# A change to a kernel

A Trainium2 kernel in raw Bass. Each change is traced through the code before it is run; then its result is given, and at the end why.

## The inputs

From the reference program:

~~~python
D_MODEL = 1024
BATCH = 1
SEQ = 256
DEPTH = 1
DEC_BATCH = 8
DEC_SEQ = 4
PAST_LEN = 1024
PAGE_SIZE = 128
M_HEADS = 4
M_DH = D_MODEL // 8
M_WIDTH = M_HEADS * M_DH
M_CHUNK = 64
A_HEADS = 8
A_KV = 2
A_HPG = A_HEADS // A_KV
A_DH = 64
A_WIDTH = A_HEADS * A_DH
CMP_STRIDE = 16
CMP_LEN = 2 * CMP_STRIDE
SEL_LEN = 64
N_SEL = 16
WINDOW = 512
Q_BLOCK = 128
SEL_Q_BLOCK = 64
ROPE_THETA = 500000.0
ROT_DIM = A_DH // 4
ATT_SCALE = A_DH ** -0.5
N_EXPERTS = 32
TOP_K = 4
D_EXPERT = D_MODEL
SWIGLU_LIMIT = 7.0
SWIGLU_ALPHA = 1.702
MOE_BLOCK = 128
EPS = 1e-6
IN_SIZES = (M_WIDTH, M_WIDTH, M_WIDTH, M_WIDTH, M_HEADS, M_HEADS, A_WIDTH, 6 * A_KV * A_DH, 3 * A_HEADS, D_MODEL, D_MODEL)
N_IN = 4 * M_WIDTH + 2 * M_HEADS + A_WIDTH + 6 * A_KV * A_DH + 3 * A_HEADS + 2 * D_MODEL
F_GATE_OFF = 4 * M_WIDTH + M_HEADS
kernel_name = 'hybrid_mlstm_nsa_moe_adaln_step'
~~~

The reference program's inputs, by name, type and shape:

~~~text
x_prompt: float32 [1, 256, 1024]
x_sample: float32 [8, 4, 1024]
cache_nsa_kv: float32 [1, 80, 128, 4, 2, 64]
state_win_kv: float32 [1, 8, 512, 2, 2, 64]
state_mlstm_C: float32 [1, 8, 4, 128, 128]
state_mlstm_n: float32 [1, 8, 4, 128]
state_mlstm_m: float32 [1, 8, 4]
page_table: int32 [8, 8]
c_prompt: float32 [1, 1024]
c_sample: float32 [8, 1024]
w_ada: float32 [1, 1024, 6144]
b_ada: float32 [1, 6144]
g_mix: float32 [1, 1024]
g_ffn: float32 [1, 1024]
w_in: float32 [1, 1024, 5408]
b_in: float32 [1, 5408]
q_norm_g: float32 [1, 64]
k_norm_g: float32 [1, 3, 64]
cmp_pe_k: float32 [1, 32, 64]
cmp_pe_v: float32 [1, 32, 64]
cmp_w_k: float32 [1, 32, 64, 64]
cmp_w_v: float32 [1, 32, 64, 64]
w_up_m: float32 [1, 512, 1024]
w_up_a: float32 [1, 512, 1024]
w_out: float32 [1, 1024, 1024]
w_router: float32 [1, 1024, 32]
b_router: float32 [1, 32]
w_gu: float32 [1, 32, 1024, 2048]
b_gu: float32 [1, 32, 2048]
w_dn: float32 [1, 32, 1024, 1024]
b_dn: float32 [1, 32, 1024]
~~~

## The kernel

This version passes the check below. Parts that the changes do not touch are left out, as marked.

~~~python
import numpy as np
import concourse.bass as bass
from concourse import mybir
from contextlib import ExitStack
F32 = mybir.dt.float32
BF16 = mybir.dt.bfloat16
I32 = mybir.dt.int32
U32 = mybir.dt.uint32
ALU = mybir.AluOpType
ACT = mybir.ActivationFunctionType
AX = mybir.AxisListType
P = 128
# ... lines 13 to 33 left out
ROW_CHUNKS = [(1024, 512, 0), (2048, 512, 512), (2560, 512, 1024), (3072, 288, 1536)]
# ... lines 35 to 40 left out
def constants():
    t = {}
    i = np.arange(P)
    t["ident"] = np.eye(P)
# ... lines 45 to 108 left out
class Steps:
    def __init__(self, eng, own, sem):
        self.eng, self.own, self.sem, self.count = eng, own, sem, {}
    def __call__(self, ins, name=None):
        name = name or self.own
        self.count[name] = self.count.get(name, 0) + 1
        ins.then_inc(self.sem(name), 1)
        self.eng.wait_ge(self.sem(name), self.count[name])
def program(nc, a, outs):
    _, CC = constants()
    ncols = max(e for _, e in CC.values())
# ... lines 120 to 122 left out
    with ctx:
        def sb(name, shape, dt=F32):
            return ctx.enter_context(nc.sbuf_tensor(name, shape, dt))
        names = {}
        def sem(name):
            if name not in names:
                names[name] = ctx.enter_context(nc.semaphore(name))
            return names[name]
        mod_dram = nc.dram_tensor("mod_rows", [1 + DB * DT, 6 * D], F32).ap()
        gate_dram = nc.dram_tensor("branch_gates", [DB * DT, AH * 3], F32).ap()
        C = sb("const_tables", [P, ncols])
# ... lines 134 to 136 left out
        def K(name, rows=P, lo=0, hi=None):
            b, e = CC[name]
            return C[0:rows, b + lo:(b + hi if hi is not None else e)]
# ... lines 140 to 171 left out
        bank_s = [ctx.enter_context(nc.psum_tensor(f"bank_s{n}", [P, 512], F32)) for n in range(4)]
        tags = {"v": [], "s": [], "v_taken": [], "s_taken": []}
        cur = {}
        def fill(pe, ring, tag):
# ... lines 176 to 179 left out
            return (bank_v if ring == "v" else bank_s)[n % 4]
        def filled(ring, ins):
            ins.then_inc(sem(f"{ring}_filled"), 1)
        def drain(eng, ring, tag):
# ... lines 184 to 187 left out
            return (bank_v if ring == "v" else bank_s)[n % 4]
# ... lines 189 to 243 left out
        gi, gf, gb, ga_, gM, gnd, gml = (take(NTOK) for _ in range(7))
# ... lines 245 to 359 left out
        ident = K("ident")
# ... lines 361 to 370 left out
        first = [(crow[0:1, :], A["c_prompt"]), (crow[1:9, :], A["c_sample"]), (C[:, 0:NEAR], A["tables"][:, 0:NEAR])]
# ... lines 372 to 383 left out
        further = [(C[:, NEAR:], A["tables"][:, NEAR:])]
# ... lines 385 to 439 left out
        at[0] = 41000
        bias3 = take(3 * D, dt=BF16)
        assert at[0] <= gT.offset
        at[0] = gT.offset + 8 * NTOK
        over_e = take(OVER, dt=I32)
        over_n = take(2, dt=I32)
        ohx = take(NBLK + 1)
        bfi = take(OVER)
        after_small = at[0]
        NE = 6
        eslots = [arena[:, n * WORDS:(n + 1) * WORDS] for n in range(NE)]
        at[0] = NE * WORDS
        xr = take(512)
        xT = take(8, CAP)
        gbuf = take(512)
        sgb = take(512)
        ub = take(512)
        assert at[0] <= h2.offset, at[0]
        at[0] = after_small
        actT = take(4, 2 * CAP)
        yb = take(512)
        oh = take(3, CAP)
        goh = take(3, 2 * CAP)
        GT = take(NTOK)
        bsel_gu = take(CAP, dt=BF16)
        bsel_dn = take(CAP, dt=BF16)
        ohb = take(3, CAP, dt=BF16)
        assert at[0] <= ARENA, at[0]
        at[0] = gT.offset
        first_parts = take(3, D, dt=BF16)
        assert at[0] <= gT.offset + 8 * NTOK
        at[0] = scale2.offset + D
        second_parts = take(3, D, dt=BF16)
        sample_parts = take(D, dt=BF16)
        assert at[0] <= shift2.offset + D
        rests = [squares, arena[:, gbuf.offset:gbuf.offset + D], x[:, 2, :]]
        sample_mid = ub.bitcast(BF16)
        cb = arena[:, scale2.offset:scale2.offset + D].rearrange("p (a b) -> p a b", a=2)
        fin = arena[:, scale2.offset:scale2.offset + 3 * D].rearrange("p (a b) -> p a b", a=3)
        ROUNDS_OVER = -(-NTOK // CAP) - 1
        def ebank(k):
            return (bank_v + bank_s)[k]
        block = ctx.enter_context(nc.Block())
        def pe_late(pe, mm, tr, col_chunk, used):
            w = weights(pe, ("up_a", 0))
            for m in range(8):
                b = fill(pe, "v", ("up_a", m))
                for t in range(4):
                    last = mm(b[:, 0:NTOK], w[:, t, m * P:(m + 1) * P], oT[:, t, :], t == 0, t == 3)
                filled("v", last)
            used(("up_a", 0), "v")
            pe.wait_ge(sem("merged_ready"), 8)
            def out_half(i, half):
                o, n = TILES[i]
                w = weights(pe, ("out", half))
                b = fill(pe, "v", ("mix", half, i))
                for t in range(8):
                    if i < 2:
                        last = mm(b[0:n, :], merged[:, t, o:o + n], w[:, t, :], t == 0, t == 7)
                    else:
                        for j in range(4):
                            last = mm(b[32 * j:32 * j + n, 0:P], merged[:, t, o:o + n], w[:, t, j * P:(j + 1) * P], t == 0, t == 7)
                filled("v", last)
                used(("out", half), "v")
            def turn_rows(k, half):
                i = ORDER[k]
                n = TILES[i][1]
                pe.wait_ge(sem("h2_rows"), 2 * k + half + 1)
                b = fill(pe, "s", ("h2T", i, half))
                for j in range(4):
                    last = tr(b[:, j * n:(j + 1) * n], h2[0:n, i, (4 * half + j) * P:(4 * half + j + 1) * P])
                filled("s", last)
            def route(k, half):
                i = ORDER[k]
                o, n = TILES[i]
                if half == 0:
                    cur["router"] = fill(pe, "v", ("router", i))
                b = cur["router"]
                after(pe, "s", ("h2T", i, half))
                for t in range(4 * half, 4 * half + 4):
# ... lines 520 to 531 stand in the diff
                out_half(i, 0)
            out_half(2, 1)
            out_half(0, 1)
            pe.wait_ge(sem("router_loaded"), 32)
            turn_rows(0, 0)
            turn_rows(0, 1)
            route(0, 0)
            route(0, 1)
            out_half(1, 1)
            turn_rows(1, 0)
            turn_rows(1, 1)
# ... lines 543 to 554 stand in the diff
            def first_gather():
                pe.wait_ge(sem("spread_ready"), 1)
                for i, (o, n) in enumerate(TILES):
                    for half in range(2):
                        last = mm(beside(5, half), oh[0:n, i, :], h2[0:n, i, half * 512:(half + 1) * 512], i == 0, i == 2)
                last.then_inc(sem("rows_filled"), 1)
            def gather(count):
                pe.wait_ge(sem("spread_ready"), count)
                pe.wait_ge(sem("parts_ready"), 3)
                for i, parts in enumerate((first_parts, second_parts)):
                    for k in range(3):
                        for half in range(2):
                            mm(beside(5, half), ohb[:, i, :], parts[:, k, half * 512:(half + 1) * 512], (i, k) == (0, 0), False)
                for half in range(2):
                    last = mm(beside(5, half), ohb[0:96, 2, :], sample_parts[0:96, half * 512:(half + 1) * 512], False, True)
                last.then_inc(sem("rows_filled"), 1)
            def turn(bank, rows, per):
                for j in range(4):
                    c = j // per * per * P + j % per
                    last = tr(ebank(bank)[:, j * P:(j + 1) * P], rows[:, c:c + (P - 1) * per + 1:per])
                return last
            def combine(bank, i):
                o, n = TILES[i]
                if i == 2:
                    for p0, half, c0 in SAMPLE_QUARTERS:
                        hp = slice(half * CAP, (half + 1) * CAP)
                        last = mm(ebank(bank)[p0:p0 + 32, 0:256], GT[hp, o:o + n], yb[hp, c0:c0 + 256], True, True)
                    return last
                for half in range(2):
                    hp = slice(half * CAP, (half + 1) * CAP)
                    last = mm(ebank(bank + half)[0:n, :], GT[hp, o:o + n], yb[hp, :], True, True)
                return last
            def pe_block(e):
                pe.wait_ge(sem("rows_turned"), e + 1)
                pe.wait_ge(sem("gu_bias_ready"), e + 1)
                pe.wait_ge(sem("gu_drained"), e + 1)
                for q in range(2):
                    for c in range(2):
                        b0 = q * D + c * 512
                        mm(beside(q, c), bsel_gu[0:96, :], bias3[0:96, b0:b0 + 512], True, False)
                for k in range(4):
                    pe.wait_ge(sem(f"expert_weights_{k}"), 16 * e + 16)
                    w = W[k].rearrange("p (t n) -> p t n", t=2)
                    for t, q in ((0, 0), (0, 1), (1, 0), (1, 1)) if k < 3 else ((0, 0), (1, 0), (0, 1), (1, 1)):
                        for c in range(2):
                            last = mm(beside(q, c), xT[:, 2 * k + t, :], w[:, t, q * D + c * 512:q * D + (c + 1) * 512], False, k == 3 and t == 1)
                        if (k, t, q) == (3, 1, 0):
                            last.then_inc(sem("gate_filled"), 1)
                    last.then_inc(sem("gu_filled"), 1)
                pe.wait_ge(sem("rows_copied"), e + 1)
                gather(e + 2)
                pe.wait_ge(sem("y_drained"), e + 1)
                pe.wait_ge(sem("dn_bias_ready"), e + 1)
                for half in range(2):
                    b0 = 2 * D + half * 512
                    mm(beside(4, half), bsel_dn[0:96, :], bias3[0:96, b0:b0 + 512], True, False)
                pe.wait_ge(sem("spread_turned"), e + 1)
                pe.wait_ge(sem("sum_drained"), 3 * e + 1)
                pe.sem_inc(sem("sum_seen"), 1)
                combine(2, 2).then_inc(sem("sum_filled"), 1)
                pe.wait_ge(sem("act_ready"), e + 1)
                turn(6, ub, 4).then_inc(sem("act_turning"), 1)
                pe.wait_ge(sem("rows_copied"), e + 2)
                turn(7, xr, 2).then_inc(sem("rows_turning"), 1)
                pe.wait_ge(sem("act_turned"), e + 1)
                for c in range(2):
                    if c == 1:
                        pe.wait_ge(sem("gated_ready"), e + 1)
                        for i, (o, n) in enumerate(TILES):
                            last = tr(ebank(6)[:, o:o + n], goh[0:n, i, :])
                        last.then_inc(sem("spread_turning"), 1)
                    pe.wait_ge(sem(f"expert_weights_{4 + c}"), 16 * e + 16)
                    w = W[4 + c].rearrange("p (t n) -> p t n", t=4)
                    for j in range(4):
                        for half in range(2):
                            last = mm(beside(4, half), actT[:, j, c * CAP:(c + 1) * CAP], w[:, j, half * 512:half * 512 + 512],
                                      False, c == 1 and j == 3)
                        if c == 0 and j % 2:
                            i = j // 2
                            pe.wait_ge(sem("sum_drained"), 3 * e + i + 2)
                            combine(2, i).then_inc(sem("sum_filled"), 1)
                    last.then_inc(sem("dn_filled"), 1)
            pe.wait_ge(sem("bias_placed"), 16 * 9)
            first_gather()
            b = fill(pe, "v", "count")
# ... lines 640 to 647 stand in the diff
            pe.sem_inc(sem("sum_seen"), 1)
            pe.wait_ge(sem("y_gated"), 1)
            for i in range(2):
                o, n = TILES[i]
                for half in range(2):
                    hp = slice(half * CAP, (half + 1) * CAP)
                    mm(ebank(2 * i + half)[0:n, :], GT[hp, o:o + n], ub[hp, :], True, True).then_inc(sem("tail_filled"), 1)
            pe.wait_ge(sem("y_drained"), done + 1)
            pe.sem_inc(sem("sum_seen"), 1)
            combine(5, 2).then_inc(sem("tail_filled"), 1)
            barrier(pe, "pe")
        def turned_groups(r, part):
            if r == 0:
                return ([(0, 1), (1, 1), (0, 0), (1, 0)], [(2, 0), (2, 1)], [(3, 0), (3, 1)])[part]
            return ([(0, 1), (1, 1), (2, 1), (0, 0), (1, 0)], [(2, 0)], [(3, 0), (3, 1)])[part]
        def rounds(turn, near, compress, norm, rows, score, pick, spans, recent, recent_out, select, between):
            def front(r, done):
                if r == 0:
                    between(done)
                    turn(r, 1)
                else:
                    turn(r, 1)
                    between(done)
                turn(r, 2)
                between(done)
                compress(r, 0)
                compress(r, 1)
                norm(r)
                near(r)
                rows(r)
            turn(0, 0)
            front(0, 0)
            for r in range(4):
                score(r)
                pick(r)
                between(r)
                spans(r)
                recent(r)
                if r < 3:
                    turn(r + 1, 0)
                else:
                    between(r)
                recent_out(r)
                select(r)
                if r < 3:
                    between(r)
                    front(r + 1, r)
                else:
                    between(r)
                    between(r)
        def blocks(eng, body, first=0):
            with eng.Fori(first, NEXP) as e:
                body(e)
            n = eng.value_load(over_n[0:1, 0:1], min_val=0, max_val=OVER)
            with eng.If(n > 0):
                with eng.Fori(NEXP, NEXP + n) as e:
                    body(e)
            return NEXP + n
        def ve_late(ve, v, got, copy, tt, ts, stt, red, recip):
            VD, add, mul, sub, mx, mn = "v_drained", ALU.add, ALU.mult, ALU.subtract, ALU.max, ALU.min
            for t_ in (EL, slot_of_tok, gate_of_tok):
                v(ve.memset(t_.rearrange("p a b -> p (a b)"), 0.0))
            for m in range(8):
                b = got(("up_a", m))
                tt(gT[:, 8 + m, :], b[:, 0:NTOK], gT[:, 8 + m, :], mul, VD)
                tt(merged[:, m, :], gT[:, m, :], gT[:, 8 + m, :], add, "merged_ready")
            def bias_part(k):
                copy(bparts[0:96, k, :], brow[0:96, :], "bias_parts" if k == 2 else None)
                if k < 2:
                    tt(brow[0:96, :], brow[0:96, :], bparts[0:96, k, :], sub)
            ve.wait_ge(sem("x_again"), 48)
            ve.wait_ge(sem("gate1_rows"), 32)
            ve.wait_ge(sem("scale2_rows"), 64)
            def residual(i, half):
                o, n = TILES[i]
                hs = slice(half * 512, half * 512 + 512)
                b = got(("mix", half, i))
                if i < 2:
                    tt(mixed[0:n, :], b[0:n, :], gate1[0:n, 0, hs], mul, VD)
                else:
# ... lines 728 to 798 left out
            b = got("count")
# ... lines 800 to 912 left out
        def se_late(se, act, got):
            SD = "s_drained"
# ... lines 915 to 944 left out
            def rows_copy(count):
                se.wait_ge(sem("rows_filled"), count)
                se.activation(xr[:, :], ebank(5)[:, :], ACT.Copy).then_inc(sem("rows_copied"), 1)
            def rows_turned(count):
                se.wait_ge(sem("rows_turning"), count)
                se.activation(xT.rearrange("p (h j) s -> p j h s", h=2), ebank(7).rearrange("p (j h s) -> p j h s", j=4, h=2),
                              ACT.Copy).then_inc(sem("rows_turned"), 1)
# ... lines 952 to 1061 left out
        def _(pe):
            def mm(out, l, r, first, last):
                return pe.matmul(out, l, r, start=first, stop=last)
            def tr(out, in_):
                n = in_.shape[0]
                return pe.transpose(out, in_, ident[0:n, 0:n])
# ... lines 1068 to 1144 left out
            def gate_groups(count):
                for _ in range(count):
# ... lines 1147 to 1349 left out
            def turn(r, part):
                tv = rows_of(r)
                for m2, kind in turned_groups(r, part):
                    pe.wait_ge(sem(f"cache_rows_{r % 2}_{m2}"), 32 * (r // 2 + 1))
                    ring = "vs"[kind]
                    b = fill(pe, ring, ("cT", r, kind, m2))
                    for g in range(2):
                        for q in range(2):
                            for par in range(2):
                                c = kind * P + g * DH
                                last = mm(b[par * DH:(par + 1) * DH, (2 * g + q) * P:(2 * g + q + 1) * P],
                                          tv[2 * m2 + q][:, par, c:c + DH], ident, True, True)
# ... lines 1362 to 1404 left out
            def up(r, count):
                if r < 3:
                    return
                for _ in range(count):
# ... lines 1409 to 1507 left out
        def _(ve):
# ... lines 1509 to 1546 left out
            def row_chunk(c):
                _, w_, zc = ROW_CHUNKS[c]
# ... lines 1549 to 1583 left out
            def roots(n, heads):
                red(rs8[0:n, 0:heads], sq[0:n, 0:heads * DH].rearrange("p (h d) -> p h d", d=DH), add, "norm_sum")
                ve.wait_ge(sem("norm_root"), v.count["norm_sum"])
# ... lines 1587 to 1741 left out
            for h in range(MH):
# ... lines 1743 to 1747 left out
                tt(WT[:, hb, 0:256], C[:, CC["causal_t"][0]:CC["zeros_t"][1]], b[:, 0:256], sub)
# ... lines 1749 to 1805 left out
            def masked(u):
# ... lines 1807 to 1811 left out
                tt(s3, b[:, 0:2 * nk].rearrange("p (h n) -> p h n", h=2),
                   C[:, m0:m0 + nk].unsqueeze(1).to_broadcast([P, 2, nk]), add, VD)
# ... lines 1814 to 1920 left out
            def up(r, count):
                if r == 3:
                    for _ in range(count):
# ... lines 1924 to 1957 left out
        def _(se):
# ... lines 1959 to 1963 left out
            SD = "s_drained"
# ... lines 1965 to 1989 left out
            def gate_groups(count):
                for _ in range(count):
# ... lines 1992 to 2152 left out
        def _(pool):
# ... lines 2154 to 2156 left out
            def cache_rows(r):
                for m in range(8):
                    pool.indirect_dma_start(out=pts[r % 2][:, m, :], out_offset=None, in_=rows,
                                            in_offset=bass.IndirectOffsetOnAxis(idx_u[:, 8 * r + m:8 * r + m + 1], 0)
                                            ).then_inc(sem(f"cache_rows_{r % 2}_{m // 2}"), 16)
# ... lines 2162 to 2222 left out
        def _(sp):
# ... lines 2224 to 2288 left out
def kernel(**inputs):
# ... lines 2290 to 2299 left out
    return tuple(r.results[0]["out_" + name] for _, name in _OUTS)
~~~

## The check

Each version is built for the chip and then run in the instruction-level simulator with its race detector on. The run must end, and the outputs must be finite and agree with the reference within bounds. A version can fail by a data race, a semaphore race, a deadlock, NaN or inf, wrong values, a read of memory that it has not written, or a refusal by the build. The simulator fills memory that was never written with NaN and refuses most reads of bytes that still belong to an earlier tile.

## Change 1, to the kernel above

~~~diff
--- before.py
+++ after.py
@@ -520,12 +520,23 @@
                     last = mm(b[0:n, 0:NEXP], h2T[:, t, o:o + n], wr[:, t, :], t == 0, t == 7)
                 if half == 1:
                     filled("v", last)
+            def unread(count):
+                n = len(tags["s"])
+                pe.wait_ge(sem("s_drained"), n - 3)
+                for _ in range(count):
+                    mm(bank_s[n % 4][:, :], ident, C[:, 0:512], True, True)
+            def unread_last(count):
+                pe.wait_ge(sem("s_drained"), len(tags["s"]))
+                for _ in range(count):
+                    mm(bank_s[2][:, :], ident, C[:, 0:512], True, True)
             def place(k):
                 i = ORDER[k]
                 n = TILES[i][1]
                 b = fill(pe, "v", ("place", i))
                 for j in ORDER[:k]:
                     mm(b[0:n, 0:NEXP], K("ones", TILES[j][1], 0, n), picked[0:TILES[j][1], j, :], j == ORDER[0], False)
+                if k:
+                    unread(1)
                 pe.wait_ge(sem("picked_ready"), k + 1)
                 filled("v", mm(b[0:n, 0:NEXP], K("upto", n, 0, n), picked[0:n, i, :], k == 0, True))
             for i in ORDER:
@@ -543,12 +554,14 @@
             place(0)
             route(1, 0)
             route(1, 1)
+            unread(2)
             turn_rows(2, 0)
             turn_rows(2, 1)
             place(1)
             route(2, 0)
             route(2, 1)
             place(2)
+            unread_last(2)
             W = eslots
             def beside(bank, half):
                 return ebank(bank)[half * CAP:(half + 1) * CAP, :]
@@ -640,8 +653,10 @@
             for i, (o, n) in enumerate(TILES):
                 last = mm(b[:, 0:NEXP], K("ones", n), picked[0:n, i, :], i == 0, i == 2)
             filled("v", last)
+            unread_last(1)
             pe.wait_ge(sem("rows_copied"), 1)
             turn(7, xr, 2).then_inc(sem("rows_turning"), 1)
+            unread_last(2)
             done = blocks(pe, pe_block)
             pe.wait_ge(sem("spread_turned"), done + 1)
             pe.wait_ge(sem("sum_drained"), 3 * done + 1)
~~~

### Trace

1. Hunks in order.
 - Hunk 1 adds two helpers. `unread(count)` waits on `s_drained` and writes `bank_s[n % 4]`. `unread_last(count)` waits on `s_drained` and writes `bank_s[2]`. Both read `ident` and `C[:, 0:512]`. `place(k)` gains `unread(1)` for k > 0, inside the open group of a v bank.
 - Hunk 2 adds `unread(2)` before `turn_rows(2, 0)` and `unread_last(2)` after `place(2)`.
 - Hunk 3 adds `unread_last(1)` after the "count" group is filled, and `unread_last(2)` after `turn(7, xr, 2)`, before `blocks`.
 - No semaphore increment, tag or allocation is added.

2. Operand legality. `mm(out, l, r, ...)` becomes `pe.matmul(out, l, r, start, stop)`. The stationary operand `ident = K("ident")` is 128 x 128 F32 in SBUF. The moving operand `C[:, 0:512]` is 128 x 512 F32 in SBUF, and the output is [128, 512] F32. That is 2048 bytes per partition, exactly one PSUM bank, and the Trainium skill (PSUM page) allows 512 fp32 columns per matmul. Contraction is over 128 rows on both sides. Does C have 512 columns? `ncols` comes from an omitted table, but "causal_t" through "zeros_t" alone spans 256 columns and "ident" and other tables stand beside it. The mask, "ones" and "upto" tables make more than 512 likely; the exact number is not printed.

3. Are those bytes of C written before this read? `first` loads `C[:, 0:NEAR]` and `further` loads `C[:, NEAR:]`. NEAR is not printed. If NEAR is below 512, PE needs an order after the second load. The added calls stand after `out_half`, `turn_rows` and `route`, all of which follow work in which VectorE used "causal_t" to "zeros_t" and the mask columns `m0:m0 + nk`. PE waited for `merged_ready` at 8, an increment by VectorE issued after that attention work. Thus both loads come before through VectorE, provided VectorE waited for the second load, and its mask reads need that. No printed line writes C later: late buffers come from `take`, in `arena`, while C is its own `sb` tensor.

4. Can the product give NaN? Each output is one C value times 1 plus other values times 0. Finite table values give finite results. An infinite mask value would give 0 times inf. The table values are in omitted lines, and nothing printed shows an infinite entry. The masks are added to scores and `causal_t` is subtracted from, which works with large finite numbers. No reader of the product exists.

5. Ring arithmetic of `unread`. Fill number f (from 0) takes bank f % 4, as `return (bank_v if ring == "v" else bank_s)[n % 4]` shows. With n = len(tags["s"]), the last holder of bank n % 4 is fill n - 4, and its drain is drain number n - 3. The wait is `s_drained >= n - 3`, exact if one drain increments once. Trips, with T fills before the h2T ones:
 - `unread(2)` stands after `turn_rows` 0 and 1, so n = T + 4. It writes bank T % 4, held by h2T of tile ORDER[0], half 0. The wait is T + 1. `route(0, 0)` already passed `after(pe, "s", ("h2T", i, half))` for it.
 - `place(1)` stands after `turn_rows(2, *)`, so n = T + 6. It writes bank (T + 2) % 4, held by h2T of ORDER[1], half 0. The wait is T + 3, and `route(1, 0)` has waited for that drain.
 - `place(2)` has n = T + 6 again: same bank, same wait. The two newest h2T fills sit in banks (T + 4) % 4 and (T + 5) % 4, so they are untouched.
 No wait can block, and no ScalarE read of the bank remains.

6. Does a dummy write damage the following real fill? After `unread(2)`, `turn_rows(2, 0)` takes bank (T + 4) % 4, the same bank. PE writes both, and the skill's TensorE page states that MATMULs start and complete in program order. The transposes are fresh writes over their own columns, and the drain waits for `filled("s", last)`, which follows both. If ORDER[2] is the 32-row tile, the transpose uses fewer rows than the dummy. The skill's collision warning concerns different row tiles of one tiling mode; a full 128-row matmul covers every row strip, so it is not a separate row tile running beside it.

7. Does `unread(1)` inside `place` break the open accumulation? The group for k = 1 starts with `start` true on the "ones" matmul in a bank_v bank, then the dummy runs with start true in bank_s, then "upto" accumulates. The PSUM page states that a `first_mm` clears bits over only the bank it writes, so the v bank keeps its bits. For k = 2 it is the same after two "ones" matmuls. The stationary operand is reloaded by each matmul call, since every call names its own `l`.

8. `unread_last` writes `bank_s[2]`, which is `ebank(6)` because `ebank(k)` indexes `bank_v + bank_s`. Its wait is for all fills, T + 6. The last h2T drain was required by `route(2, 1)`, so the wait is met. Is this count still the same at the third hunk? "count" is a v fill, so tags["s"] is unchanged. `s_drained` is not cleared in any printed line.

9. Who uses bank 6 at that time? `first_gather` writes `beside(5, ...)`; ScalarE reads `ebank(5)` for xr. `turn(7, xr, 2)` writes bank 7 and ScalarE reads `ebank(7)`. Both are different banks, so no collision. In `pe_block`, bank 6 is first written by `turn(6, ub, 4)`, later by `tr(ebank(6)[:, o:o + n], goh...)`, both on PE after the dummies. Their readers wait for `act_turning` and `spread_turning`, which are attached to those later instructions. Could VectorE touch bank 6 early, since `spread_turned >= 1` at e = 0 precedes any `spread_turning`? That first increment must come from a setup step that needs no PE transpose, and no data in bank 6 exists for it; its lines are omitted, but no PE producer for such a read stands in the printed PE code.

10. Open groups around hunk 3. `filled("v", last)` closes "count" before `unread_last(1)`. The bank 5 group of `first_gather` is closed by i == 2. `turn(7)` is in bank 7 and carries its increment on its own last transpose, so the dummies behind it do not delay or falsify `rows_turning`. In e = 0 the first real matmuls go to banks 0 to 3, with start true, gated by their own waits.

11. Semaphores. The additions only wait, on `s_drained`, at thresholds already passed by PE; no increment or clear is added. A meeting of different increments would need several engines draining the s ring, and the all-fills threshold is met only by the whole count. No cycle arises.

12. Weighing. The riskiest new access is `mm(bank_s[2][:, :], ...)`, outside the ring discipline. It is closed by `pe.wait_ge(sem("s_drained"), len(tags["s"]))` and by PE being the next user of bank 6. Remaining doubt lies in unprinted facts: the width of C, its mask values and early VectorE setup of PSUM. The results of the dummies are never read, so outputs should be unchanged, and the forecast is a pass.

Verdict before the run: it passes the check (chance of passing: 91 in 100).

### Result

The version passed the check. It also gave the right result on a Trainium2 chip.

## Why change 1 passed

A near version failed with a data race:

~~~text
PsumBankConflict: PSUM bank conflict (core 0): Activation READ(bank_s3) and the earlier PE WRITE(bank_s3) both use PSUM bank 7, partitions 0-31, and nothing orders them: the earlier instruction is PE instruction #2134 and engine Activation is only synchronized with PE instructions through #2132.
Prior Instruction I-2792 :  PE Matmult out=[dt.float32@bank_s3_set:[[512, 128], [1, 512]]] in=[dt.float32@const_tables_set:[[2727, 128], [1, 512]], dt.float32@const_tables_set:[[2727, 128], [1, 128]]] start_tensor_calc=True stop_tensor_calc=True tile_size=(128, 128) tile_position=(0, 0) 
[cut]
~~~

From that version to this one:

~~~diff
--- before.py
+++ after.py
@@ -526,4 +526,8 @@
                 for _ in range(count):
                     mm(bank_s[n % 4][:, :], ident, C[:, 0:512], True, True)
+            def unread_last(count):
+                pe.wait_ge(sem("s_drained"), len(tags["s"]))
+                for _ in range(count):
+                    mm(bank_s[2][:, :], ident, C[:, 0:512], True, True)
             def place(k):
                 i = ORDER[k]
@@ -558,5 +562,5 @@
             route(2, 1)
             place(2)
-            unread(2)
+            unread_last(2)
             W = eslots
             def beside(bank, half):
@@ -650,8 +654,8 @@
                 last = mm(b[:, 0:NEXP], K("ones", n), picked[0:n, i, :], i == 0, i == 2)
             filled("v", last)
-            unread(1)
+            unread_last(1)
             pe.wait_ge(sem("rows_copied"), 1)
             turn(7, xr, 2).then_inc(sem("rows_turning"), 1)
-            unread(2)
+            unread_last(2)
             done = blocks(pe, pe_block)
             pe.wait_ge(sem("spread_turned"), done + 1)
~~~

The easiest place to break is the pair of dummy matmuls after `turn(7, xr, 2).then_inc(sem("rows_turning"), 1)`. ScalarE may start reading `ebank(7)`, which is `bank_s[3]`, as soon as that increment lands, and no PE instruction between `turn(7, xr, 2)` and the `rows_turned` wait that opens `pe_block` is ordered against the read. `unread_last(2)` writes `bank_s[2]`, bank 6. PE's own next writers there are `turn(6, ub, 4)` and the `goh` transposes, whose readers wait on later increments. The last ring holder of that bank is covered by `pe.wait_ge(sem("s_drained"), len(tags["s"]))`.

The near version called `unread(2)` there. The message puts its write on `bank_s3`, bank 7, so n % 4 was 3. Its wait, `s_drained >= n - 3`, counts ring drains only, and `turn(7, ...)` is outside the ring. The message says Activation is synchronized with PE through #2132, while the write is #2134. This fits a last transpose at #2132 followed by two dummies. The ScalarE reader is likely the copy in `rows_turned`; the message does not print it.

The rule, from the message and the PSUM page of the Trainium skill: accesses by two engines to one bank and quadrant must be ordered.

The trace in hindsight. The forecast was right. Steps 8 and 9 decided it: `bank_s[2]` is bank 6, the wait covers every ring fill, and the ScalarE reads near the dummies are of banks 5 and 7.
Step 10 is false in "the first real matmuls go to banks 0 to 3": `beside(q, c)` with q in 0, 1 gives banks 0 and 1, with c choosing the partition half.
Recounted, step 5 holds. The near message's n % 4 = 3 gives T % 4 = 1, so the two newest h2T fills sit in `bank_s[1]` and `bank_s[2]`, and the full-count wait covers the last of them, a drain that `route(2, 1)` had already waited for.
The message's row length of 2727 settles the width of C. The pass settles, for the simulator, the load of C and the early use of bank 6. Steps 3, 4, 9 and 11 rested on left-out lines.

To carry over. When extra matmuls are put into PSUM banks outside the ring's bookkeeping, work out the bank at each call site and check that the wait covers every reader of it, including readers of direct `ebank(...)` writes that the ring's drain count never sees.
